# A change to a kernel

A Trainium2 kernel in raw Bass. Each change is traced through the code before it is run; then its result is given, and at the end why.

## The inputs

From the reference program:

~~~python
D_MODEL = 1024
BATCH = 1
SEQ = 1024
DEPTH = 1
CHUNK = 128
A_WIDTH = D_MODEL
A_GROUPS = 8
A_GROUP_DIM = A_WIDTH // A_GROUPS
N_HEADS = 16
HEAD_DIM = 64
B_WIDTH = N_HEADS * HEAD_DIM
DILATED_PATTERNS = ((128, 1), (512, 4), (2048, 16))
BLOCK = 128
N_BRANCHES = 2
EPS = 1e-6
NEG_INF = -1e30
IN_COLS = 3 * A_WIDTH + 4 * B_WIDTH + N_BRANCHES * D_MODEL
DEPTH_2 = 2
N_A = DEPTH_2 // 2
N_B = DEPTH_2 - N_A
EXPAND = 2
D_INNER = EXPAND * D_MODEL
SSM_HEAD_DIM = 64
SSM_HEADS = D_INNER // SSM_HEAD_DIM
N_GROUPS = 4
HEADS_PER_GROUP = SSM_HEADS // N_GROUPS
D_STATE = 128
CONV_K = 4
CONV_DIM = D_INNER + 2 * N_GROUPS * D_STATE
IN_PROJ_DIM = 2 * D_INNER + 2 * N_GROUPS * D_STATE + SSM_HEADS
DT_MIN = 0.001
DT_MAX = 0.1
SB_HEAD_DIM = 64
SB_HEADS = D_MODEL // SB_HEAD_DIM
SB_WIDTH = SB_HEADS * SB_HEAD_DIM
SB_BLOCK = 128
PLE_DIM = 256
NORM_EPS = 1e-6
_drawn_inputs = setup_inputs
def setup_inputs(seed=0):
    out = dict(first_inputs(seed))
    for name, value in second_inputs(seed + 1).items():
        if name != "x":
            out[name + "_2"] = value
    return out
def setup_inputs(seed=0):
    import zlib
    import numpy as np
    out = dict(_drawn_inputs(seed))
    spreads = {}
    factors = {'g_v': 6.271,
     'm_conv_b_2': 5.911,
     'kv_norm_2': 4.08,
     'k_norm_2': 8.0,
     's_norm_2': 4.242,
     'q_norm_2': 8.0,
     'ple_norm_2': 5.928}
    for name, (base, spread) in spreads.items():
        noise = np.random.default_rng([zlib.crc32(name.encode()), seed]).standard_normal(out[name].shape)
        drawn = base * np.exp(spread * noise) if base else spread * noise
        out[name] = __import__('jax').numpy.asarray(drawn.astype(out[name].dtype))
    for name, factor in factors.items():
        out[name] = (out[name] * factor).astype(out[name].dtype)
    return out
~~~

## The kernel

This version passes the check below. Parts that the changes do not touch are left out, as marked.

~~~python
from contextlib import ExitStack
import numpy as np
import concourse.bass as bass
from concourse import mybir
F32 = mybir.dt.float32
F32R = mybir.dt.float32r
ALU = mybir.AluOpType
ACT = mybir.ActivationFunctionType
P = 128
S = 1024
DM = 1024
KT = DM // P
# ... lines 13 to 15 left out
HEADS = 16
HD = 64
PAIRS = HEADS // 2
NEG = -1e30
GROUPS = 4
GT = 4
# ... lines 22 to 26 left out
FIRST, N_TILES = {}, 0
for _name, _n in STAGES.items():
    FIRST[_name] = N_TILES
# ... lines 30 to 32 left out
VEC, N_VEC = {}, 0
# ... lines 34 to 38 left out
class Kernel:
    def __init__(self, nc, ctx, io):
        self.nc, self.io = nc, io
        self.taken = []
        def sb(name, shape, dt=F32):
            return ctx.enter_context(nc.sbuf_tensor(name, shape, dt))
# ... lines 45 to 51 left out
        self.acc = sb("acc", [P, S])
# ... lines 53 to 57 left out
        self.w_hi = ctx.enter_context(nc.semaphore("w_hi"))
        self.w_lo = ctx.enter_context(nc.semaphore("w_lo"))
    def semaphores(self, prefix):
        def sem(name):
            self.taken.append(self.nc.alloc_semaphore(prefix + name))
            return self.taken[-1]
# ... lines 64 to 70 left out
    def load_weight(self, sp, n, s):
        sp.dma_start(self.wraw[:, s, :, :], self.io["w"][n, :, :, :]).then_inc(self.w_land[s], 16)
    def load_ahead(self, sp, stage, skip_last=False):
        n0, count = FIRST[stage], STAGES[stage]
        pairs = count // 2 - (1 if skip_last else 0)
        with sp.Fori(0, pairs) as i:
            for s in range(2):
                sp.wait_ge(self.w_lo, 2 * i + (n0 + s + 1))
                self.load_weight(sp, 2 * i + (n0 + s + 2), s)
    def split_hi(self, act, lap, s):
        act.wait_ge(self.w_land[s], 16 * lap + 16)
        act.activation(self.whi[:, s, :, :], self.wraw[:, s, :, :], ACT.Copy).then_inc(self.w_hi, 1)
    def split_lo(self, dve, lap, s):
        dve.wait_ge(self.w_hi, 2 * lap + (s + 1))
        dve.tensor_tensor(self.wlo[:, s, :, :], self.wraw[:, s, :, :],
                          self.whi[:, s, :, :].bitcast(F32), ALU.subtract).then_inc(self.w_lo, 1)
# ... lines 87 to 91 left out
    def dense(self, pe, out, s, xhi, xlo, x_ready=None):
        for k in range(KT):
            if x_ready is not None:
                pe.wait_ge(x_ready, k + 1)
            for half in range(2):
                last = self.products(pe, out[:, half * H:half * H + H], s, k, k, xhi, xlo, half,
                                     k == 0, k == KT - 1)
        return last
# ... lines 100 to 161 left out
def stage_v(K, x_sb, xhi, xlo, vN):
    nc, n0 = K.nc, FIRST["v"]
    with ExitStack() as ctx:
        sem = K.semaphores("v_")
        D = ctx.enter_context(nc.psum_tensor("v_D", [P, 2, S], F32))
        turned = ctx.enter_context(nc.psum_tensor("v_turned", [P, S], F32))
        sums = ctx.enter_context(nc.psum_tensor("v_sums", [P, H], F32))
        scaled = ctx.enter_context(nc.sbuf_tensor("v_scaled", [P, 2, S], F32))
# ... lines 170 to 172 left out
        mm, evac, gelu, vsq, vacc = sem("mm"), sem("evac"), sem("gelu"), sem("vsq"), sem("vacc")
# ... lines 174 to 287 left out
def stage_ug(K, D, xhi, xlo, vN, yhi, ylo):
    nc, io, n0 = K.nc, K.io, FIRST["ug"]
    with ExitStack() as ctx:
        sem = K.semaphores("ug_")
# ... lines 292 to 296 left out
        u, gate = K.sq[:, 0, :], K.sq[:, 1, :]
        y = K.acc[:, :]
        mm, u_scaled, g_scaled, u_gelu, g_silu = sem("mm"), sem("us"), sem("gs"), sem("gelu"), sem("silu")
        ws_land, bs_land, select_go = sem("ws_land"), sem("bs_land"), sem("select_go")
        wm_done, v_scaled, mix, biased, uy, y_done = sem("wm"), sem("vs"), sem("mix"), sem("biased"), sem("uy"), sem("y")
        y_hi, y_lo = sem("y_hi"), sem("y_lo")
        with nc.Block() as block:
# ... lines 304 to 339 left out
            def _(act):
                def group(g):
# ... lines 342 to 350 left out
                    act.activation(yhi[:, g, :], y, ACT.Copy).then_inc(y_hi, 1)
# ... lines 352 to 354 left out
            def _(dve):
# ... lines 356 to 360 left out
                def group(g, last=False):
                    gv = K.vec[:, bass.ds(g + VEC["g_v"], 1)]
                    dve.wait_ge(mm, 2 * g + 1)
# ... lines 364 to 369 left out
                    dve.scalar_tensor_tensor(m, m, gv, b, ALU.mult, ALU.add).then_inc(biased, 1)
# ... lines 371 to 375 left out
                    dve.wait_ge(mm, 2 * g + 2)
                    dve.tensor_tensor(gate, D[:, 1, :], K.R[:, :], ALU.mult).then_inc(g_scaled, 1)
                    K.split_lo(dve, g + (n0 // 2 + 1), 1)
                    dve.wait_ge(g_silu, g + 1)
                    dve.tensor_tensor(y, u, gate, ALU.mult).then_inc(y_done, 1)
                    dve.wait_ge(y_hi, g + 1)
                    dve.tensor_tensor(ylo[:, g, :], y, yhi[:, g, :].bitcast(F32), ALU.subtract).then_inc(y_lo, 1)
# ... lines 383 to 388 left out
def stage_pa(K, D, xhi, xlo, yhi, ylo, spill):
    nc, n0 = K.nc, FIRST["pa"]
    with ExitStack() as ctx:
        sem = K.semaphores("pa_")
        gate, merged = K.sq[:, 0, :], K.sq[:, 1, :]
        mm, g_scaled, g_sig, m_done, spilled = sem("mm"), sem("gs"), sem("sig"), sem("merged"), sem("spilled")
        with nc.Block() as block:
# ... lines 396 to 399 left out
            def _(pool):
                with pool.Fori(0, KT) as j:
                    pool.wait_ge(m_done, j + 2)
                    pool.dma_start(spill[j, :, :], merged).then_inc(spilled, 16)
                pool.wait_ge(spilled, 16 * KT)
            @block.tensor
            def _(pe):
                def gate_tile(j):
                    pe.wait_ge(K.w_lo, 2 * j + (n0 + 1))
                    pe.wait_ge(g_scaled, j + 1)
                    K.dense(pe, D[:, 0, :], 0, xhi, xlo).then_inc(mm, 1)
                def proj_tile(j):
                    pe.wait_ge(K.w_lo, 2 * j + (n0 + 2))
                    pe.wait_ge(m_done, j + 1)
                    K.dense(pe, D[:, 1, :], 1, yhi, ylo).then_inc(mm, 1)
                pe.sem_inc(mm, 1)
# ... lines 416 to 420 left out
            def _(act):
                def tile(j):
                    act.wait_ge(g_scaled, j + 2)
                    act.activation(gate, gate, ACT.Sigmoid).then_inc(g_sig, 1)
                    for s in range(2):
                        act.wait_ge(mm, 2 * j + s + 1)
                        K.split_hi(act, j + (n0 // 2 + 1), s)
                with act.Fori(0, KT) as j:
                    tile(j)
            @block.vector
            def _(dve):
                def tile(j):
                    dve.wait_ge(mm, 2 * j + 1)
                    dve.wait_ge(m_done, j + 1)
                    dve.tensor_tensor(gate, D[:, 0, :], K.R[:, :], ALU.mult).then_inc(g_scaled, 1)
                    K.split_lo(dve, j + (n0 // 2 + 1), 0)
                    dve.wait_ge(mm, 2 * j + 2)
                    dve.wait_ge(g_sig, j + 1)
                    if not (isinstance(j, int) and j == 0):
                        dve.wait_ge(spilled, 16 * j)
                    dve.tensor_tensor(merged, D[:, 1, :], gate, ALU.mult).then_inc(m_done, 1)
                    K.split_lo(dve, j + (n0 // 2 + 1), 1)
                for q in (g_scaled, m_done):
                    dve.sem_inc(q, 1)
                tile(0)
                with dve.Fori(1, KT) as j:
                    tile(j)
UNITS = [4, 4, 4, 3, 2, 4, 4, 3, 3, 3, 3, 2, 2, 4, 4, 3, 4, 4, 4]
N_UNITS = 4 * 2 * KT
SLOT_OF = [slot for slot, n in enumerate(UNITS) for _ in range(n)]
# ... lines 451 to 457 left out
def turns_of(slot):
    return [(u, g) for u in range(8) for g in range(U_GROUPS[u])
# ... lines 460 to 466 stand in the diff
    TK, TQ, TV, TG = range(4)
    with ExitStack() as ctx:
        sem = K.semaphores(name + "_")
        sb = lambda n, shape: ctx.enter_context(nc.sbuf_tensor(f"{name}_{n}", shape, F32))
# ... lines 471 to 475 left out
        gT, y_sb = sb("gT", [P, 2, S]), sb("y", [P, S])
        qT, kT = K.sq[:, 0, :], K.sq[:, 1, :]
# ... lines 478 to 484 left out
        vT = K.acc
# ... lines 486 to 490 left out
        dn, evac = sem("dn"), sem("evac")
        v_turn, v_hi, v_lo = sem("v_turn"), sem("v_hi"), sem("v_lo")
        qk, biased, ex = sem("qk"), sem("biased"), sem("ex")
        turn, t_hi, t_lo, pv, ri, even = sem("turn"), sem("t_hi"), sem("t_lo"), sem("pv"), sem("ri"), sem("even")
        reduce_go = sem("reduce_go")
# ... lines 496 to 502 stand in the diff
            def _(sp):
                for h in range(2):
                    sp.dma_start(bias[:, h, :], io["alibi"][h, :, :]).then_inc(b_land[h], 16)
                def pair(p):
                    for c in range(4):
# ... lines 508 to 526 stand in the diff
                    pool.wait_ge(k_hi, P_ + 1)
                    pool.sem_inc(dma_go, 1)
                    for h in range(2):
                        pool.dma_start(stack[HD - HD * h:P - HD * h, q, 2 + h, :],
                                       stack[HD * h:HD * h + HD, q, 2 + h, :]).then_inc(stacked, 16)
                def low_k(p, q):
                    pool.wait_ge(k_hi, p + 1)
                    if p > 0:
                        pool.wait_ge(even, 16 * p)
                    for h in range(2):
                        rows_h = slice(HD * h, HD * h + HD)
                        pool.tensor_tensor(k_low[rows_h, h, :], kT[rows_h, :],
                                           stack[rows_h, q, 2 + h, :].bitcast(F32), ALU.subtract).then_inc(k_lo, 1)
                        pool.wait_ge(k_lo, 2 * p + (h + 1))
                def output(p, q):
                    pool.wait_ge(y_add, 8 * p + 9)
                    pool.wait_ge(silu, p + 1)
# ... lines 544 to 556 stand in the diff
                    pool.dma_start(out[p, :, :], y_sb[:, :]).then_inc(y_left, 16)
                    pool.wait_ge(y_left, 16 * p + 16)
                    pool.sem_inc(y_free, 1)
# ... lines 560 to 562 left out
                split(0, 2)
                stack_parts(0, 0)
                low_k(0, 0)
# ... lines 566 to 575 stand in the diff
            @block.tensor
            def _(pe):
                def units(p, a, b):
                    for u in range(a, b):
                        c, half, k = u // (2 * KT), (u // KT) % 2, u % KT
                        if half == 0 and k == 0:
                            pe.wait_ge(K.w_lo, 4 * p + (n0 + c + 1))
                        if k == 0:
                            pe.wait_ge(evac, 8 * p + (2 * c + half + 1))
                        last = K.products(pe, D[:, half * H:half * H + H], c % 2, k, k, xhi, xlo, half,
                                          k == 0, k == KT - 1)
                        if k == KT - 1:
                            last.then_inc(dn, 1)
                def turn_v(p, g):
                    pe.wait_ge(evac, 8 * p + (2 * TV + g + 3))
                    if not (isinstance(p, int) and p == 0 and g == 0):
                        pe.wait_ge(v_lo, 2 * p + g)
                    for c in range(4):
                        col = (4 * g + c) * P
                        last = pe.transpose(pV[:, c * P:c * P + P], vT[:, col:col + P], K.ident[:, :])
                    last.then_inc(v_turn, 1)
                def score(p, q, r):
# ... lines 598 to 603 left out
                    for c0 in range(0, (i + 1) * P, H):
                        c1 = min(c0 + H, (i + 1) * P)
                        pe.matmul(scores[:, c0:c1], stack[:, q, h, i * P:i * P + P], stack[:, q, 2 + h, c0:c1],
                                  start=True, stop=False)
                        last = pe.matmul(scores[:, c0:c1], stack[:, q, h, i * P:i * P + P],
# ... lines 609 to 637 left out
                    last.then_inc(pv, 1)
                def pair(p, q, more):
                    u = 0
# ... lines 641 to 649 stand in the diff
                            turn_weights(p, unit, g)
                        if more and slot in (17, 18):
                            turn_v(p + 1, slot - 17)
                pe.sem_inc(pv, 2)
                pe.sem_inc(turn, 4)
                for c in range(4):
                    units(0, 16 * c, 16 * c + 16)
                for g in range(2):
                    turn_v(0, g)
# ... lines 659 to 664 stand in the diff
                    if not (isinstance(p, int) and p == 0 and c < 2):
                        act.wait_ge(dn, 8 * p + (2 * c - 2))
                    K.split_hi(act, 2 * p + (n0 // 2 + c // 2), c % 2)
# ... lines 668 to 674 left out
                def gate(p, q):
                    act.wait_ge(evac, 8 * p + 10)
                    act.activation(gT[:, q, :], gT[:, q, :], ACT.Silu).then_inc(silu, 1)
                def high(p, q, c):
                    act.wait_ge(evac, 8 * p + (2 * c + 4))
                    src, at, done = (qT, 0, q_hi) if c == TQ else (kT, 2, k_hi)
                    for h in range(2):
                        rows_h = slice(HD * h, HD * h + HD)
                        last = act.activation(stack[rows_h, q, at + h, :], src[rows_h, :], ACT.Copy)
                    last.then_inc(done, 1)
                def weights(p, r):
# ... lines 686 to 689 left out
                    act.activation(row, row, ACT.Exp, scale=-1.0,
# ... lines 691 to 703 left out
                def pair(p, q, more):
                    for slot in range(19):
# ... lines 706 to 709 left out
                        if slot < 16:
                            weights(p, slot)
                        if slot == 1:
# ... lines 713 to 727 stand in the diff
                    if more:
                        high_v(p + 1, 1 - q, 1)
                    part_y(p, 7)
# ... lines 731 to 733 left out
                high(0, 0, TQ)
# ... lines 735 to 737 left out
                for p in range(PAIRS):
                    pair(p, p % 2, p < PAIRS - 1)
            @block.vector
            def _(dve):
                def scale(p, q, c, half):
                    cols = slice(half * H, half * H + H)
                    dve.wait_ge(dn, 8 * p + (2 * c + half + 1))
                    if c == TK and not (p == 0):
                        dve.wait_ge(k_lo, 2 * p)
# ... lines 747 to 753 stand in the diff
                        dve.tensor_tensor(dst, D[:, cols], K.R[:, cols], ALU.mult).then_inc(evac, 1)
                def low_q(p, q, h):
                    dve.wait_ge(q_hi, p + 1)
                    rows_h = slice(HD * h, HD * h + HD)
                    dve.tensor_tensor(stack[HD - HD * h:P - HD * h, q, h, :], qT[rows_h, :],
                                      stack[rows_h, q, h, :].bitcast(F32), ALU.subtract).then_inc(q_lo, 1)
                def add_bias(p, r):
# ... lines 761 to 768 left out
                    dve.tensor_tensor_reduce(rows[:, ROW_AT[r]:ROW_AT[r] + n], scores[:, 0:n], bias[:, h, S - n:S],
                                             -1.0, 3e38, ALU.add, ALU.min, stat[:, r:r + 1]).then_inc(biased, 1)
# ... lines 771 to 790 left out
                def add_y(p, u):
# ... lines 792 to 796 left out
                    dve.tensor_tensor(y_sb[rows_h, 2 * P * j:2 * P * j + 2 * P], pO[rows_h, 0:2 * P],
                                      part[rows_h, :], ALU.add).then_inc(y_add, 1)
                def pair(p, q, more):
                    for slot in range(19):
                        if 1 <= slot <= 16:
                            normalise(p, slot - 1)
                        if slot in range(5, 19, 2):
                            add_y(p, slot // 2 - 2)
                        for unit, g in turns_of(slot - 1):
# ... lines 806 to 823 stand in the diff
                dve.sem_inc(biased, 1)
                dve.sem_inc(t_lo, 2)
                dve.sem_inc(y_add, 1)
                for c in range(4):
                    for half in range(2):
                        scale(0, 0, c, half)
                    if c == TQ:
                        for h in range(2):
                            low_q(0, 0, h)
                for g in range(2):
# ... lines 834 to 907 stand in the diff
        sem = K.semaphores(name + "_")
        D = ctx.enter_context(nc.psum_tensor(name + "_D", [P, 2, S], F32))
        x_hi, x_lo, mm, added, landed = sem("x_hi"), sem("x_lo"), sem("mm"), sem("added"), sem("landed")
        sq_done, acc_done = sem("sq"), sem("acc")
        src_land = [sem(f"src_land{k}") for k in range(KT // 2)]
        with nc.Block() as block:
            @block.sync
            def _(sp):
# ... lines 916 to 919 left out
                K.load_ahead(sp, name)
# ... lines 921 to 924 left out
            def _(pe):
                def tiles(i, first=False):
                    for s in range(2):
                        n = 2 * i + s
                        pe.wait_ge(K.w_lo, n + (n0 + 1))
                        if not first:
                            pe.wait_ge(added, n - 1)
                        K.dense(pe, D[:, s, :], s, xhi, xlo, x_lo if first and s == 0 else None).then_inc(mm, 1)
                tiles(0, first=True)
                with pe.Fori(1, KT // 2) as i:
                    tiles(i)
            @block.scalar
            def _(act):
# ... lines 938 to 941 left out
                def tiles(i, first=False):
                    for s in range(2):
                        n = 2 * i + s
                        act.wait_ge(mm, n + 1)
                        K.split_hi(act, i + (n0 // 2 + 1), s)
                        K.square_tile(act, K.sq[:, s, :], f_sb[:, n, :], n, added, n + 1, acc_done,
                                      first).then_inc(sq_done, 1)
# ... lines 949 to 952 left out
            def _(dve):
                def tiles(i):
                    for s in range(2):
                        n = 2 * i + s
                        dve.wait_ge(mm, n + 1)
                        dve.tensor_tensor(f_sb[:, n, :], D[:, s, :], f_sb[:, n, :], ALU.add).then_inc(added, 1)
# ... lines 959 to 973 left out
def stage_dt(K, x_sb, f_sb, xhi, xlo, dt, dte, acum, e_acum, e_end, acum_dram):
    nc, io = K.nc, K.io
    with ExitStack() as ctx:
        sem = K.semaphores("dt_")
        sb = lambda n, shape, dt=F32: ctx.enter_context(nc.sbuf_tensor("dt_" + n, shape, dt))
        D = ctx.enter_context(nc.psum_tensor("dt_D", [P, S], F32))
# ... lines 980 to 990 left out
        f_done, x_hi, x_lo, sq_done, acc_done = sem("f"), sem("x_hi"), sem("x_lo"), sem("sq"), sem("acc")
# ... lines 992 to 994 left out
        landed, h_done, l_done, mm = sem("landed"), sem("hi"), sem("lo"), sem("mm")
# ... lines 996 to 1108 left out
def stage_ssm(K, xhi, xlo, f_sb, dt, dte, acum, e_acum, e_end, acum_dram):
    nc, io, n0 = K.nc, K.io, FIRST["ssm"]
    with ExitStack() as ctx:
        sem = K.semaphores("ssm_")
        sb = lambda n, shape, dt=F32: ctx.enter_context(nc.sbuf_tensor("ssm_" + n, shape, dt))
        D = ctx.enter_context(nc.psum_tensor("ssm_D", [P, S], F32))
# ... lines 1115 to 1127 left out
        yhi = sb("yhi", [P, GT, S], F32R)
# ... lines 1129 to 1131 left out
        ylo = sb("ylo", [P, GT, S], F32R)
# ... lines 1133 to 1139 left out
        dn, evac = sem("dn"), sem("evac")
# ... lines 1141 to 1146 left out
        silu, yz, y_hi, y_lo = sem("silu"), sem("yz"), sem("y_hi"), sem("y_lo")
# ... lines 1148 to 1153 left out
        with nc.Block() as block:
# ... lines 1155 to 1179 left out
            def _(pe):
                def units(g, c, a, b):
                    for q in range(a, b):
                        half, k = q // KT, q % KT
                        if q == 0:
                            pe.wait_ge(K.w_lo, GROUP_TILES * g + (n0 + c + 1))
                        if k == 0:
                            pe.wait_ge(evac, OUTS * g + (2 * c + half + 1))
                        last = K.products(pe, D[:, half * H:half * H + H], c % 2, k, k, xhi, xlo, half,
                                          k == 0, k == KT - 1)
                        if k == KT - 1:
                            last.then_inc(dn, 1)
# ... lines 1192 to 1274 left out
            def _(act):
                def split(g, m, outs):
                    act.wait_ge(dn, OUTS * g + outs)
                    K.split_hi(act, 7 * g + (n0 // 2 + m // 2), m % 2)
                def conv_tile(c, g):
                    return (BC[:, c, :], 16 + 4 * c + g) if c < 2 else (xs[:, c - 2, :], 4 * g + (c - 2))
                def group(g):
                    for c in range(6):
                        dst, t = conv_tile(c, g)
                        act.wait_ge(evac, OUTS * g + (2 * c + 4))
                        act.activation(dst, u[:, c % 2, :], ACT.Identity,
                                       scale=K.vec[:, bass.ds(4 * t + (VEC["conv_w"] + 3), 1)],
# ... lines 1287 to 1312 left out
                    def high_y(k, cols):
                        act.sem_inc(high_go, 1)
                        return act.activation(yhi[:, k, cols], xs[:, k, cols], ACT.Copy,
                                              scale=K.vec[:, bass.ds(4 * g + (VEC["y_norm"] + k), 1)])
# ... lines 1317 to 1342 left out
            def _(dve):
                def split(g, m):
                    K.split_lo(dve, 7 * g + (n0 // 2 + m // 2), m % 2)
                def scale(g, o, dst, half):
                    cols = slice(half * H, half * H + H)
                    dve.wait_ge(dn, OUTS * g + (o + 1))
                    dve.tensor_tensor(dst[:, cols], D[:, cols], K.R[:, cols], ALU.mult).then_inc(evac, 1)
# ... lines 1350 to 1490 left out
def stage_stick(K, xhi, xlo, f_sb, f_dram, stack, out):
    nc, io = K.nc, K.io
    name = "stick"
    n0 = FIRST[name]
    TK, TV, TQ, TG = range(4)
    with ExitStack() as ctx:
        sem = K.semaphores(name + "_")
        sb = lambda n, shape: ctx.enter_context(nc.sbuf_tensor(f"{name}_{n}", shape, F32))
        ps = lambda n, cols: ctx.enter_context(nc.psum_tensor(f"{name}_{n}", [P, cols], F32))
        D = ps("D", S)
# ... lines 1501 to 1504 left out
        gT, y_sb = sb("gT", [P, 2, S]), sb("y", [P, S])
        qT = sb("qT", [P, S])
# ... lines 1507 to 1513 left out
        vT = K.acc
# ... lines 1515 to 1524 left out
        kT = K.sq[:, 0, :]
        kRaw, square, kN = K.sq[:, 0, :], K.sq[:, 1, :], K.sq[:, 1, :]
        dn, evac = sem("dn"), sem("evac")
# ... lines 1528 to 1537 left out
        f_stored, reloaded = sem("f_stored"), sem("reloaded")
        q_hi, q_lo, k_hi, k_lo, stacked = sem("q_hi"), sem("q_lo"), sem("k_hi"), sem("k_lo"), sem("stacked")
        y_left, y_free, dma_go = sem("y_left"), sem("y_free"), sem("dma_go")
        with nc.Block() as block:
# ... lines 1542 to 1561 left out
            def _(pe):
                def units(p, a, b):
                    for u in range(a, b):
                        c, half, k = u // (2 * KT), (u // KT) % 2, u % KT
                        if half == 0 and k == 0:
                            pe.wait_ge(K.w_lo, 4 * p + (n0 + c + 1))
                        if k == 0:
                            pe.wait_ge(evac, 8 * p + (2 * c + half + 1))
                        if isinstance(p, int) and p == 0 and u < KT:
                            pe.wait_ge(x_lo, k + 1)
                        last = K.products(pe, D[:, half * H:half * H + H], c % 2, k, k, xhi, xlo, half,
                                          k == 0, k == KT - 1)
                        if k == KT - 1:
                            last.then_inc(dn, 1)
# ... lines 1576 to 1690 left out
            def _(act):
                def split(p, c):
                    if not (isinstance(p, int) and p == 0 and c < 2):
                        act.wait_ge(dn, 8 * p + (2 * c - 2))
                    if not (isinstance(p, int) and p == PAIRS):
                        act.wait_ge(w_gain, 4 * p + (c + 1))
                    K.split_hi(act, 2 * p + (n0 // 2 + c // 2), c % 2)
# ... lines 1698 to 1715 left out
                def store_k(p, q, g):
                    act.wait_ge(k_back, 2 * p + (g + 1))
                    act.activation(kT[:, g * H:g * H + H], pV[:, :], ACT.Copy,
                                   scale=gains[:, 0:1]).then_inc(k_done, 1)
# ... lines 1720 to 1738 left out
                def gate(p, q):
# ... lines 1740 to 1742 left out
                def weights(p, q, r):
# ... lines 1744 to 1752 left out
                    act.activation(keep[:, r % 2, S - n:S], scores[:, 0:n], ACT.Sigmoid,
                                   scale=q_neg[:, q, col:col + 1]).then_inc(kept, 1)
                    act.activation(rows[:, ROW_AT[r]:ROW_AT[r] + n], scores[:, 0:n], ACT.Sigmoid,
                                   scale=q_pos[:, q, col:col + 1]).then_inc(sig, 1)
# ... lines 1757 to 1808 left out
            def _(dve):
                def split(p, c):
                    K.split_lo(dve, 2 * p + (n0 // 2 + c // 2), c % 2)
                def scale(p, q, c, half):
                    cols = slice(half * H, half * H + H)
                    dve.wait_ge(dn, 8 * p + (2 * c + half + 1))
                    if c == TK and not (p == 0):
                        dve.wait_ge(k_lo, 2 * p)
                    if c == TV and not (p == 0):
                        dve.wait_ge(v_turn, 2 * p)
                        dve.wait_ge(gated, p)
                    dst = {TV: vT[:, cols], TQ: qT[:, cols], TK: kRaw[:, cols], TG: gT[:, q, cols]}[c]
                    dve.tensor_tensor(dst, D[:, cols], K.R[:, cols], ALU.mult).then_inc(evac, 1)
# ... lines 1822 to 1936 left out
            def _(pool):
# ... lines 1938 to 1952 left out
                def stack_parts(p, q):
                    pool.wait_ge(k_hi, p + 1)
                    pool.sem_inc(dma_go, 1)
                    for h in range(2):
                        pool.dma_start(stack[HD - HD * h:P - HD * h, q, 2 + h, :],
                                       stack[HD * h:HD * h + HD, q, 2 + h, :]).then_inc(stacked, 16)
                def low_k(p, q):
                    pool.wait_ge(k_hi, p + 1)
                    if not (p == 0):
                        pool.wait_ge(qk, 16 * p)
                    for h in range(2):
                        rows_h = slice(HD * h, HD * h + HD)
                        pool.tensor_tensor(k_low[rows_h, h, :], kT[rows_h, :],
                                           stack[rows_h, q, 2 + h, :].bitcast(F32), ALU.subtract).then_inc(k_lo, 1)
                        pool.wait_ge(k_lo, 2 * p + (h + 1))
# ... lines 1968 to 1971 left out
                def gate(p, q):
# ... lines 1973 to 2020 left out
def weight_tiles(w):
    k, n = w.shape
    return w.reshape(k // P, P, n // P, P).transpose(2, 1, 0, 3)
def columns(v):
    return np.reshape(v, (-1, P)).T
def stage_ple(K, layer, xhi, xlo, f_sb, unused, squared, out=None):
    nc, io, name = K.nc, K.io, f"ple{layer}"
    n0 = FIRST[name]
    KP = 2
    with ExitStack() as ctx:
        sem = K.semaphores(name + "_")
        sb = lambda n, shape, dt=F32: ctx.enter_context(nc.sbuf_tensor(f"{name}_{n}", shape, dt))
        D = ctx.enter_context(nc.psum_tensor(name + "_D", [P, 2, S], F32))
# ... lines 2034 to 2037 left out
        w_hi, w_lo = sb("w_hi", [P, KT, KP, P], F32R), sb("w_lo", [P, KT, KP, P], F32R)
        gate = K.sq
# ... lines 2040 to 2042 left out
        mm, pm, scaled, sig, gated, added = sem("mm"), sem("pm"), sem("scaled"), sem("sig"), sem("gated"), sem("added")
# ... lines 2044 to 2047 left out
        with nc.Block() as block:
# ... lines 2049 to 2054 left out
            def _(pe):
                if squared:
                    K.norm_sums(pe, sums, sums_done)
                for j in range(KT):
                    s = j % 2
                    pe.wait_ge(K.w_lo, n0 + j + 1)
                    if j >= 2:
                        pe.wait_ge(added, j + 1)
                    K.dense(pe, D[:, s, :], s, xhi, xlo, x_lo if j == 0 else None).then_inc(mm, 1)
# ... lines 2064 to 2082 left out
            def _(act):
# ... lines 2084 to 2094 left out
                def tiles(i, first=False, last=False):
                    for s in range(2):
                        n = 2 * i + s
                        act.wait_ge(scaled, n + 1)
                        act.activation(gate[:, s, :], gate[:, s, :], ACT.Sigmoid).then_inc(sig, 1)
                        if not last:
                            act.wait_ge(mm, n + 1)
                            K.split_hi(act, i + (n0 // 2 + 1), s)
                        if out is None:
                            K.square_tile(act, squares[:, s, :], f_sb[:, n, :], n, added, n + 3, new_acc,
                                          first).then_inc(new_sq, 1)
# ... lines 2106 to 2110 left out
            def _(pool):
                if out is None:
                    K.sum_tiles(pool, squares, new_sq, new_acc)
                else:
                    tiles = out.rearrange("(k p) t -> k p t", p=P)
                    with pool.Fori(0, KT) as n:
# ... lines 2117 to 2120 left out
            def _(dve):
# ... lines 2122 to 2125 left out
                dve.tensor_tensor(w_lo[:, :, :, :], w_raw[:, :, :, :], w_hi[:, :, :, :].bitcast(F32),
# ... lines 2127 to 2132 left out
                def tiles(i, last=False):
                    for s in range(2):
                        n = 2 * i + s
                        dve.wait_ge(mm, n + 1)
                        dve.wait_ge(added, n + 1)
                        dve.tensor_tensor(gate[:, s, :], D[:, s, :], K.R[:, :], ALU.mult).then_inc(scaled, 1)
                        if not last:
                            K.split_lo(dve, i + (n0 // 2 + 1), s)
                        dve.wait_ge(pm, n + 1)
                        dve.wait_ge(sig, n + 1)
                        dve.tensor_tensor(gate[:, s, :], pP[:, s, :], gate[:, s, :], ALU.mult).then_inc(gated, 1)
                        dve.wait_ge(gated, n + 1)
                        dve.tensor_tensor(f_sb[:, n, :], f_sb[:, n, :], gate[:, s, :], ALU.add).then_inc(added, 1)
                with dve.Fori(0, KT // 2 - 1) as i:
                    tiles(i)
                tiles(KT // 2 - 1, last=True)
def bass_program(nc, io, out):
    with ExitStack() as ctx:
        K = Kernel(nc, ctx, io)
        def tensors(stack, *names, dt=F32):
# ... lines 2153 to 2158 stand in the diff
        ctx.callback(K.clear_semaphores)
        with ExitStack() as b1:
            with ExitStack() as shared:
                stack = shared.enter_context(nc.sbuf_tensor("stack", [P, 2, 4, S], F32R))
            f_sb, = tensors(b1, "f1")
            with ExitStack() as b2:
# ... lines 2165 to 2169 left out
                with ExitStack() as b3:
                    yhi, ylo = tensors(b3, "ya_hi", "ya_lo", dt=F32R)
                    D = b3.enter_context(nc.psum_tensor("a_D", [P, 2, S], F32))
                    stage_ug(K, D, xhi, xlo, vN, yhi, ylo)
                    stage_pa(K, D, xhi, xlo, yhi, ylo, branch_a)
# ... lines 2175 to 2183 stand in the diff
                    with ExitStack() as b4:
                        merged = f_sb
                        x1, = tensors(b4, "x1")
                        stage_residual(K, "out", merged, xhi, xlo, x1, x_dram)
# ... lines 2188 to 2190 left out
                with nc.sbuf_tensor("ple_in", [P, 4, S], F32) as unused:
                    stage_ple(K, 0, xhi, xlo, f_sb, unused, squared=False)
                K.clear_semaphores()
                stage_stick(K, xhi, xlo, f_sb, f_dram, stack, y_dram)
                with ExitStack() as b3:
                    h, = tensors(b3, "h")
                    stage_residual(K, "sout", f_sb, xhi, xlo, h, f_dram, y_dram)
                    stage_ple(K, 1, xhi, xlo, h, f_sb, squared=True, out=out)
def kernel(**inputs):
    import concourse.bacc as bacc
    from concourse.bass_utils import run_bass_kernel_spmd
    a = {k: np.asarray(v) for k, v in inputs.items()}
# ... lines 2203 to 2210 stand in the diff
        (0, channels), (channels, 2 * channels), (2 * channels, 2 * channels + state),
        (2 * channels + state, 2 * channels + 2 * state)))
    for g in range(GROUPS):
        of = slice(GT * g, GT * g + GT)
        m_out = weight_tiles(a["m_out_2"][0][GC * g:GC * g + GC]).reshape(4, 2, P, GT, P)
        weights += [b[g:g + 1], c[g:g + 1], xs[of], z[of], m_out.transpose(0, 2, 1, 3, 4).reshape(4, P, KT, P)]
    k2, v2 = weight_tiles(a["w_kv_2"]).reshape(2, 8, P, KT, P)
    q2, gate2 = weight_tiles(a["s_in_2"][0]).reshape(2, 8, P, KT, P)
    weights += [weight_tiles(a["ple_gate_2"][0]), merge(k2, v2, q2, gate2), weight_tiles(a["s_out_2"][0]),
                weight_tiles(a["ple_gate_2"][1])]
# ... lines 2221 to 2239 left out
    arrays = {
# ... lines 2241 to 2247 left out
        "w_dt": np.ascontiguousarray(weight_tiles(w_dt)[0]),
        "dt_head": np.stack([a["m_dt_bias_2"][0], a["m_A_log_2"][0]]),
# ... lines 2250 to 2259 left out
~~~

## The check

Each version is built for the chip and then run in the instruction-level simulator with its race detector on. The run must end, and the outputs must be finite and agree with the reference within bounds. A version can fail by a data race, a semaphore race, a deadlock, NaN or inf, wrong values, a read of memory that it has not written, or a refusal by the build. The simulator fills memory that was never written with NaN and refuses most reads of bytes that still belong to an earlier tile.

## Change 1, to the kernel above

~~~diff
--- before.py
+++ after.py
@@ -460,7 +460,7 @@
             if slot == 2 * u + 2 + int(g >= (U_GROUPS[u] + 1) // 2)]
 def half_done_slot(c, half):
     return SLOT_OF[(2 * c + half) * KT + KT - 1]
-def stage_attention(K, D, xhi, xlo, stack, out, y_first):
+def stage_attention(K, D, xhi, xlo, stack, out, y_first, gates):
     nc, io = K.nc, K.io
     name = "att"
     n0 = FIRST[name]
@@ -496,7 +496,7 @@
         y_part, y_add, y_out, silu = sem("y_part"), sem("y_add"), sem("y_out"), sem("silu")
         q_hi, q_lo, k_hi, k_lo, stacked = sem("q_hi"), sem("q_lo"), sem("k_hi"), sem("k_lo"), sem("stacked")
         y_left, y_free, dma_go = sem("y_left"), sem("y_free"), sem("dma_go")
-        reloaded = sem("reloaded")
+        reloaded, gates_left = sem("reloaded"), sem("gates_left")
         b_land = [sem(f"b_land{h}") for h in range(2)]
         with nc.Block() as block:
             @block.sync
@@ -508,19 +508,23 @@
                         n = 4 * p + (n0 + 4 + c)
                         sp.wait_ge(K.w_lo, n + 1)
                         K.load_weight(sp, n + 2, c % 2)
-                        if c % 2 == 1:
+                        if c % 2 == 1 and p < PAIRS - 1:
                             h = c // 2
                             sp.wait_ge(biased, 16 * p + (8 * h + 8 + 1))
                             sp.dma_start(bias[:, h, :], io["alibi"][2 * p + (2 + h), :, :]).then_inc(b_land[h], 16)
                 for c in range(4):
                     sp.wait_ge(K.w_lo, n0 + c + 1)
                     K.load_weight(sp, n0 + c + 2, c % 2)
-                for p in range(PAIRS - 1):
+                for p in range(PAIRS):
                     pair(p)
                 sp.wait_ge(qk, 16 * (PAIRS - 1))
                 sp.wait_ge(y_left, 16 * (KT // 2))
                 sp.dma_start(y_first[:, 0:KT // 2, :], out[0:KT // 2].rearrange("k p t -> p k t")).then_inc(reloaded, 16)
+                for c, tile in enumerate((kT, qT, vT[:, :], gT[:, 0, :])):
+                    sp.wait_ge(evac, 8 * PAIRS + (2 * c + 4))
+                    sp.dma_start(gates[c, :, :], tile).then_inc(gates_left, 16)
                 sp.wait_ge(reloaded, 16)
+                sp.wait_ge(gates_left, 64)
             @block.gpsimd
             def _(pool):
                 def stack_parts(P_, q):
@@ -544,13 +548,15 @@
                     pool.tensor_tensor(y_sb[:, :], y_sb[:, :], gT[:, q, :], ALU.mult).then_inc(y_out, 1)
                 def split(p, c):
                     K.split_lo(pool, 2 * p + (n0 // 2 + c // 2), c % 2)
-                def ahead(p, q):
+                def ahead(p, q, more):
                     split(p, 1)
                     split(p, 2)
-                    stack_parts(p, q)
+                    if more:
+                        stack_parts(p, q)
                     split(p, 3)
                     split(p + 1, 0)
-                    low_k(p, q)
+                    if more:
+                        low_k(p, q)
                 def store(p):
                     pool.wait_ge(y_out, p + 1)
                     pool.sem_inc(dma_go, 1)
@@ -566,10 +572,7 @@
                 split(0, 3)
                 split(1, 0)
                 for p in range(PAIRS):
-                    if p < PAIRS - 1:
-                        ahead(p + 1, (p + 1) % 2)
-                    else:
-                        split(p + 1, 1)
+                    ahead(p + 1, (p + 1) % 2, p < PAIRS - 1)
                     output(p, p % 2)
                     store(p)
                 pool.wait_ge(y_left, 16 * PAIRS)
@@ -641,9 +644,8 @@
                     for slot in range(19):
                         if slot < 16:
                             score(p, q, slot)
-                        n_units = UNITS[slot] if more else int(slot < 2 * KT)
-                        units(p + 1, u, u + n_units)
-                        u += n_units
+                        units(p + 1, u, u + UNITS[slot])
+                        u += UNITS[slot]
                         for unit, g in turns_of(slot - 1):
                             values(p, q, unit, g)
                         for unit, g in turns_of(slot):
@@ -659,6 +661,7 @@
                 pe.wait_ge(zeroed, 1)
                 for p in range(PAIRS):
                     pair(p, p % 2, p < PAIRS - 1)
+                units(PAIRS + 1, 0, 2 * KT)
             @block.scalar
             def _(act):
                 def split(p, c):
@@ -713,15 +716,15 @@
                             split(p + 1, 1)
                         if slot == 17:
                             gate(p, q)
+                        if slot == half_done_slot(0, 1) + 1:
+                            split(p + 1, 2)
+                        if slot == half_done_slot(1, 1) + 1:
+                            split(p + 1, 3)
                         if more:
-                            if slot == half_done_slot(0, 1) + 1:
-                                split(p + 1, 2)
-                            if slot == half_done_slot(1, 1) + 1:
-                                split(p + 1, 3)
                             for c in (TK, TQ):
                                 if slot == half_done_slot(c, 1) + 1:
                                     high(p + 1, 1 - q, c)
-                        if more and slot == half_done_slot(2, 1) + 1:
+                        if slot == half_done_slot(2, 1) + 1:
                             split(p + 2, 0)
                         if more and slot == 18:
                             high_v(p + 1, 1 - q, 0)
@@ -747,7 +750,7 @@
                     if c == TV and not (p == 0):
                         dve.wait_ge(v_turn, 2 * p)
                     dst = {TV: vT[:, cols], TQ: qT[:, cols], TK: kT[:, cols], TG: gT[:, q, cols]}[c]
-                    if c == TQ:
+                    if c == TQ and p < PAIRS:
                         dve.scalar_tensor_tensor(dst, D[:, cols], HD ** -0.5, K.R[:, cols],
                                                  ALU.mult, ALU.mult).then_inc(evac, 1)
                     else:
@@ -806,18 +809,18 @@
                             low_weights(p, unit, g)
                         if slot < 16:
                             add_bias(p, slot)
+                        for c in range(4):
+                            for half in range(2):
+                                if half_done_slot(c, half) + 1 == slot:
+                                    scale(p + 1, 1 - q, c, half)
                         if more:
-                            for c in range(4):
-                                for half in range(2):
-                                    if half_done_slot(c, half) + 1 == slot:
-                                        scale(p + 1, 1 - q, c, half)
                             for h in range(2):
                                 if slot == half_done_slot(TQ, 1) + 2 + h:
                                     low_q(p + 1, 1 - q, h)
                         if more and slot == 18:
                             low_v(p + 1, 1 - q, 0)
+                    scale(p + 1, 1 - q, 3, 1)
                     if more:
-                        scale(p + 1, 1 - q, 3, 1)
                         low_v(p + 1, 1 - q, 1)
                     add_y(p, 7)
                 dve.sem_inc(evac, 2)
@@ -834,74 +837,110 @@
                     low_v(0, 0, g)
                 for p in range(PAIRS):
                     pair(p, p % 2, p < PAIRS - 1)
-def stage_pb(K, D, xhi, xlo, y_dram, y, yhi, ylo, spill, merged):
-    nc, n0 = K.nc, FIRST["pb"]
+def stage_pb(K, D, xhi, xlo, y_dram, y, yhi, ylo, spill, gates, merged):
+    nc, n0 = K.nc, FIRST["pb"] + 4
+    HALF = KT // 2
     with ExitStack() as ctx:
         sem = K.semaphores("pb_")
         D2 = ctx.enter_context(nc.psum_tensor("pb_D2", [P, S], F32))
         gate, part_a = K.sq[:, 0, :], K.sq[:, 1, :]
-        y_hi, y_lo, y_land = sem("y_hi"), sem("y_lo"), [sem(f"y_land{k}") for k in range(KT // 2)]
+        loaded_gate = [K.acc[:, :], gate]
+        y_hi, y_lo, y_land = sem("y_hi"), sem("y_lo"), [sem(f"y_land{k}") for k in range(HALF)]
         mm, g_scaled, g_sig, prod, m_done, a_land = sem("mm"), sem("gs"), sem("sig"), sem("prod"), sem("merged"), sem("a_land")
+        g_land = [sem("g_land0"), sem("g_land1")]
         with nc.Block() as block:
             @block.sync
             def _(sp):
-                for k in range(KT // 2):
-                    sp.dma_start(y[:, KT // 2 + k, :], y_dram[KT // 2 + k, :, :]).then_inc(y_land[k], 16)
-                K.load_ahead(sp, "pb")
+                for k in range(HALF):
+                    sp.dma_start(y[:, HALF + k, :], y_dram[HALF + k, :, :]).then_inc(y_land[k], 16)
+                with sp.Fori(1, 7) as i:
+                    for s in range(2):
+                        sp.wait_ge(K.w_lo, 2 * i + (n0 + s - 1))
+                        K.load_weight(sp, 2 * i + (n0 + s), s)
             @block.gpsimd
             def _(pool):
-                with pool.Fori(0, KT) as j:
-                    pool.wait_ge(m_done, j + 1)
-                    pool.dma_start(part_a, spill[j, :, :]).then_inc(a_land, 16)
+                pool.dma_start(loaded_gate[0], gates[0, :, :]).then_inc(g_land[0], 16)
+                for i in range(KT):
+                    pool.wait_ge(m_done, i + 1)
+                    pool.dma_start(part_a, spill[(HALF + i) % KT, :, :]).then_inc(a_land, 16)
+                    if HALF <= i < KT - 1:
+                        pool.dma_start(loaded_gate[(i + 1) % 2], gates[i + 1 - HALF, :, :]).then_inc(g_land[(i + 1) % 2], 16)
             @block.tensor
             def _(pe):
-                def tile(j, first=False):
-                    if first:
+                def gate_tile(i):
+                    if i == 0:
                         pe.sem_inc(mm, 1)
                     else:
-                        pe.wait_ge(K.w_lo, 2 * j + (n0 + 1))
-                        pe.wait_ge(g_scaled, j)
+                        pe.wait_ge(K.w_lo, 2 * i + (n0 + 1))
+                        pe.wait_ge(g_scaled, i)
                         K.dense(pe, D[:, :], 0, xhi, xlo).then_inc(mm, 1)
-                    pe.wait_ge(K.w_lo, 2 * j + (n0 + 2))
-                    if not first:
-                        pe.wait_ge(prod, j)
-                    K.dense(pe, D2[:, :], 1, yhi, ylo, y_lo if first else None).then_inc(mm, 1)
-                tile(0, first=True)
-                with pe.Fori(1, KT) as j:
-                    tile(j)
+                def early_tile(i):
+                    pe.wait_ge(K.w_lo, 2 * i + (n0 + 2))
+                    if i >= 1:
+                        pe.wait_ge(prod, i)
+                    K.dense(pe, D2[:, :], 1, yhi, ylo, y_lo if i == 0 else None).then_inc(mm, 1)
+                def late_tile(i):
+                    pe.wait_ge(K.w_lo, n0 + HALF + i + 1)
+                    if i == HALF:
+                        pe.wait_ge(g_scaled, HALF)
+                    else:
+                        pe.wait_ge(prod, i - 1)
+                    K.dense(pe, D2[:, :] if i % 2 else D[:, :], i % 2, yhi, ylo).then_inc(mm, 1)
+                for i in range(HALF):
+                    gate_tile(i)
+                    early_tile(i)
+                for i in range(HALF, KT):
+                    late_tile(i)
             @block.scalar
             def _(act):
-                def tile(j):
-                    act.wait_ge(g_scaled, j + 1)
+                def early_tile(i):
+                    act.wait_ge(g_scaled, i + 1)
                     act.activation(gate, gate, ACT.Sigmoid).then_inc(g_sig, 1)
                     for s in range(2):
-                        act.wait_ge(mm, 2 * j + s + 1)
-                        K.split_hi(act, j + (n0 // 2 + 1), s)
+                        act.wait_ge(mm, 2 * i + s + 1)
+                        K.split_hi(act, i + (n0 // 2 + 1), s)
+                def late_tile(i):
+                    act.wait_ge(g_land[i % 2], 16 * ((i - HALF) // 2) + 16)
+                    act.activation(loaded_gate[i % 2], loaded_gate[i % 2], ACT.Sigmoid).then_inc(g_sig, 1)
+                    act.wait_ge(mm, HALF + i + 1)
+                    K.split_hi(act, n0 // 2 + HALF + (i - HALF) // 2 + 1, i % 2)
+                K.split_hi(act, n0 // 2, 1)
                 for k in range(KT):
-                    if k >= KT // 2:
-                        act.wait_ge(y_land[k - KT // 2], 16)
+                    if k >= HALF:
+                        act.wait_ge(y_land[k - HALF], 16)
                     K.tile_hi(act, yhi, y, k, None, y_hi)
-                with act.Fori(0, KT) as j:
-                    tile(j)
+                for i in range(HALF):
+                    early_tile(i)
+                for i in range(HALF, KT):
+                    late_tile(i)
             @block.vector
             def _(dve):
-                def tile(j):
-                    dve.wait_ge(mm, 2 * j + 1)
-                    dve.wait_ge(m_done, j + 1)
+                def merge_tile(i, tile, product):
+                    dve.wait_ge(g_sig, i + 1)
+                    dve.tensor_tensor(tile, product, tile, ALU.mult).then_inc(prod, 1)
+                    dve.wait_ge(prod, i + 1)
+                    dve.wait_ge(a_land, 16 * i + 16)
+                    dve.tensor_tensor(merged[:, (HALF + i) % KT, :], tile, part_a, ALU.add).then_inc(m_done, 1)
+                def early_tile(i):
+                    dve.wait_ge(mm, 2 * i + 1)
+                    dve.wait_ge(m_done, i + 1)
                     dve.tensor_tensor(gate, D[:, :], K.R[:, :], ALU.mult).then_inc(g_scaled, 1)
-                    K.split_lo(dve, j + (n0 // 2 + 1), 0)
-                    dve.wait_ge(mm, 2 * j + 2)
-                    dve.wait_ge(g_sig, j + 1)
-                    dve.tensor_tensor(gate, D2[:, :], gate, ALU.mult).then_inc(prod, 1)
-                    dve.wait_ge(prod, j + 1)
-                    dve.wait_ge(a_land, 16 * j + 16)
-                    dve.tensor_tensor(merged[:, j, :], gate, part_a, ALU.add).then_inc(m_done, 1)
-                    K.split_lo(dve, j + (n0 // 2 + 1), 1)
+                    K.split_lo(dve, i + (n0 // 2 + 1), 0)
+                    dve.wait_ge(mm, 2 * i + 2)
+                    merge_tile(i, gate, D2[:, :])
+                    K.split_lo(dve, i + (n0 // 2 + 1), 1)
+                def late_tile(i):
+                    dve.wait_ge(mm, HALF + i + 1)
+                    merge_tile(i, loaded_gate[i % 2], D2[:, :] if i % 2 else D[:, :])
+                    K.split_lo(dve, n0 // 2 + HALF + (i - HALF) // 2 + 1, i % 2)
                 dve.sem_inc(m_done, 1)
+                K.split_lo(dve, n0 // 2, 1)
                 for k in range(KT):
                     K.tile_lo(dve, ylo, yhi, y, k, None, y_hi, y_lo)
-                with dve.Fori(0, KT) as j:
-                    tile(j)
+                for i in range(HALF):
+                    early_tile(i)
+                for i in range(HALF, KT):
+                    late_tile(i)
 def stage_residual(K, name, src, xhi, xlo, f_sb, x_dram, src_dram=None):
     nc, n0 = K.nc, FIRST[name]
     with ExitStack() as ctx:
@@ -2153,6 +2192,7 @@
             return [stack.enter_context(nc.sbuf_tensor(n, [P, KT, S], dt)) for n in names]
         branch_a = nc.dram_tensor("branch_a", (KT, P, S), F32, kind="Internal").ap()
         y_dram = nc.dram_tensor("y_b", (KT, P, S), F32, kind="Internal").ap()
+        gates = nc.dram_tensor("gates", (4, P, S), F32, kind="Internal").ap()
         f_dram = nc.dram_tensor("f_copy", (P, KT, S), F32, kind="Internal").ap()
         acum_dram = nc.dram_tensor("acum_rows", (NC, SH, P), F32, kind="Internal").ap()
         x_dram = io["xT"].rearrange("(k p) t -> p k t", p=P)
@@ -2175,9 +2215,9 @@
                 y = f_sb
                 with ExitStack() as b3:
                     D = b3.enter_context(nc.psum_tensor("b_D", [P, S], F32))
-                    stage_attention(K, D, xhi, xlo, stack, y_dram, y)
+                    stage_attention(K, D, xhi, xlo, stack, y_dram, y, gates)
                     yhi, ylo = tensors(b3, "yb_hi", "yb_lo", dt=F32R)
-                    stage_pb(K, D, xhi, xlo, y_dram, y, yhi, ylo, branch_a, y)
+                    stage_pb(K, D, xhi, xlo, y_dram, y, yhi, ylo, branch_a, gates, y)
                 with ExitStack() as b3:
                     heads = [b3.enter_context(nc.sbuf_tensor("heads_" + n, [P, NC * SH], F32))
                              for n in ("dt", "dte", "acum", "e_acum", "e_end")]
@@ -2203,8 +2243,9 @@
     def merge(*xs):
         return np.stack(xs, 1).reshape(-1, P, KT, P)
     u, v, gate, q, k, val, b_gate, g_a, g_b = weight_tiles(a["w_in"][0]).reshape(9, 8, P, KT, P)
+    proj_b = weight_tiles(a["w_proj_b"][0])
     weights = [v, merge(u, gate), merge(g_a, weight_tiles(a["w_proj_a"][0])), merge(k, q, val, b_gate),
-               merge(g_b, weight_tiles(a["w_proj_b"][0])), weight_tiles(a["w_out"][0])]
+               g_b[0:4], merge(g_b[4:8], proj_b[4:8]), proj_b[0:4], weight_tiles(a["w_out"][0])]
     m_in = a["m_in_2"][0]
     channels, state = GROUPS * GC, GROUPS * P
     z, xs, b, c = (weight_tiles(m_in[:, i:j]) for i, j in (
~~~

### Trace

1. The hunks, in order.
 - `stage_attention` takes `gates`, and semaphore `gates_left` is added.
 - SP runs 8 pairs, skips the bias load at p=7, and stores kT, qT, vT and gT[:,0] to DRAM `gates`.
 - Pool: `ahead(8, 0, False)` does four low splits without stack_parts or low_k.
 - PE: full UNITS in the last pair, then `units(PAIRS + 1, 0, 2 * KT)` into D.
 - ACT: splits (8,2), (8,3) and (9,0) are added.
 - DVE: scales of "pair 8" are added, with no HD factor.
 - `stage_pb` is rewritten: n0 is 4 higher, four early tiles, four late tiles, K.acc as a second gate buffer, and `g_land[2]`.
 - `bass_program` adds DRAM `gates` (4,P,S). The host reorders the pb weights.

2. Weight order. Write A for attention's first tile, so pb's block starts at A+32. Host order is g_b[0:4] at A+32..35, then g_b[4],proj[4],...,g_b[7],proj[7] at A+36..43, then proj[0:4] at A+44..47. That is 4+8+4 = 16 tiles, the old count, so later stages keep their indices. Pair 8 with c=0..3 uses A+32..35. pb's n0 is A+36.

3. Loads and slots. Attention's start-up loop loads A+2..A+5, and pair p loads 4p+A+6+c. At p=7 that is A+34..A+37, the last after `w_lo` >= A+36, so slot 1's tile A+35 is already split. pb's `Fori(1, 7)` at i=1, s=0 waits n0+1 and loads n0+2; at i=6, s=1 it waits n0+12 and loads n0+13 = A+49. Old `load_ahead` ended at (A+32)+17 = A+49. The two agree.

4. High splits. Does ACT overwrite a `whi` slot in use? `split(8,2)` waits dn 66 and `split(8,3)` 68. `split(9,0)` waits 8*9-2 = 70, when tile (8,2), the previous user of slot 0, is finished. UNITS accumulate as 4,8,12,15,17,21,25,28,31,34,37,39,41,45,49,52,56,60,64; units 15, 31 and 47 end in slots 3, 9 and 14, so the splits sit in slots 4, 10 and 15. The lap for (9,0) is 18+A/2, which is tile A+36. Right.

5. Low splits on Pool. `ahead(8,...)` gives (8,1),(8,2),(8,3),(9,0), bringing `w_lo` to A+37. PE needs A+33+c for pair 8 and A+37 for `units(9)`. Could Pool block PE? Pool reaches `ahead(8)` after `store(6)`, as in earlier pairs, and its waits are only on `w_hi` from ACT's slots 1, 4, 10 and 15. `output(7)` comes after and waits for `y_add`, which no split needs. No cycle appears.

6. dn and evac. evac starts at 2. Scales of pairs 0..8 number 72, so the end value is 74. PE in pair 8, c=3, half=1 waits 72, met by 70 scales, the one two back in the same bank. `units(9)` waits 73 and 74, the latter met by `scale(8,0,3,1)` placed after the slot loop. That scale waits dn 72, given by unit 63 in slot 18. The D banks are therefore emptied before reuse, and the chain ends.

7. Does a pair-8 scale destroy something still read?
 - kT: waits `k_lo` >= 16, i.e. all eight low_k pairs; each follows `k_hi`, so the ACT read is over too.
 - qT: the last readers are `high(7,1,TQ)` and `low_q(7)`. low_q waits `q_hi`, so the ACT read is over, and increments `q_lo`; the order of its own read before the scale rests on PE's wait for `q_lo` in `score`, in lines left out, ahead of the pair-8 units whose `dn` the scale waits for.
 - vT: waits `v_turn` >= 16, all turns of pairs 0..7.
 - gT[:,0]: last read by Pool's `output(6)`. No TG wait is printed in `scale`. `y_free` follows `store(6)`; the start of `add_y` is left out, but y_sb itself is single and must be free before add_y(7,0) writes it at slot 5. The TG scales come at slots 17 and 19. Pair 7's own scale into gT[:,1] relied on the same order, and the new write is the next trip of that pattern. This rests on the omitted `add_y` wait.

8. Gate stores. They wait evac 64+2c+4 = 68, 70, 72, 74. With base 2 these mean both halves of c are written. After them no printed line writes these four tiles: `high`, `low_q`, `low_k` and the turns are under `more`, and `gate(7,1)` touches gT[:,1]. Four DMAs share `gates_left`, yet only the full 64 is waited for, so the shared-count trap (16 reached by mixed completions) does not arise. DRAM data and source reads are finished before SP leaves. The names are k, q, v, g at indices 0..3, matching g_b[0..3].

9. Does `y_first` clash with `stack`? f1 is allocated after `shared` closes and can lie on `stack`. The reload fills four tiles, half 0, after qk 112 (pair 6's scores). Writers of stack half 0 for a pair 8 would be high, stack_parts and low_q; all three remain under `more`. No new writer.

10. Scaling values. `if c == TQ and p < PAIRS` keeps HD ** -0.5 off g_b[1]; the others multiply D by R. pb's late tiles apply Sigmoid without R. The value is applied once.

11. pb's entry. D holds g_b[4] in both banks, from `units(9)`; its early_tile(0) on DVE waits mm 1 from `pe.sem_inc(mm, 1)`, and no new write of D precedes. Tile n0+1 is split by `K.split_hi(act, n0 // 2, 1)` and `split_lo`, which waits w_hi n0+2: n0+1 from attention plus one. PE's first early_tile waits w_lo n0+2, so it is fed.

12. pb's early trips. At i=0 mm goes 1, 2; at i=3, 7, 8. ACT splits n0+2+2i+s after mm 2i+s+1, the end of the old slot user. gate_tile(i) waits g_scaled i and early D2 waits prod i. Both protect the banks. The last early split is n0+9.

13. pb's late trips. PE uses tile n0+4+i: i=4 is n0+8, slot 0, bank pair D, after g_scaled 4; i=5 is D2 after prod 4 (early 3's read); i=6 is D after prod 5; i=7 is D2 after prod 6. mm is 9..12, matching `HALF + i + 1`. Splits at i=4..7 are n0+10, 11, 12, 13, each in the slot just freed. PE i=6 needs w_lo n0+11, which DVE gives in late 4. The total ends with both tiles of the next stage split, as before.

14. Gate buffers. gates[0] goes to K.acc at once; K.acc's store was waited for in step 8. Pool at i=4 has m_done >= 5 (1 seed + 4 merges), so early 3 has finished with `gate`, and gates[1] lands there. i=5: m_done 6, merge 4 done, K.acc reused for gates[2]. i=6: m_done 7, gates[3] into `gate`. ACT waits 16,16,32,32 on semaphores 0,1,0,1, each with one DMA in flight. Is the second DMA after one wait unordered? Pool issues it after the first from the same sequencer, whose wait precedes both, and DMA engines themselves hold no waits.

15. Merge. `(HALF + i) % KT` gives 4,5,6,7,0,1,2,3 for both spill and merged, with proj and gate in the same order. merged aliases y, but PE's `early_tile(0)` waits for `y_lo` up to 8 before the mm 2 that DVE waits for ahead of the first merge, so all eight `tile_lo` calls, each after `y_hi`, are complete by then. part_a is refilled after m_done i+1 and read after a_land 16i+16. The product takes one PSUM operand, legal for VectorE. The `prod` wait covers the same-engine read.

16. Space and semaphores: no SBUF or PSUM tensor is added. Three semaphores are added; the total cannot be formed, since allocations are left out.

17. No fault follows from the printed lines. The riskiest access is the pair-8 scale into gT[:,0], ordered through y_sb's release before `add_y(7, 0)`; next is the reload of `gate` at i=4, closed by `pool.wait_ge(m_done, i + 1)`. Remaining doubt lies in omitted aliases and the semaphore total. The forecast is a pass.

Verdict before the run: it passes the check (chance of passing: 86 in 100).

### Result

The version passed the check. It also gave the right result on a Trainium2 chip.

## Why change 1 passed

A near version failed with a semaphore race:

~~~text
SemaphoreRace: Pool (I-8989) increments semaphore 198:pb_g_land from 32 to 48 and is not ordered after Activation (I-9609)'s wait for it >= 32, which can be met by Pool (I-8986) (incremented it to 32) and also by this update: on hardware the wait may pass after either.
~~~

From that version to this one:

~~~diff
--- before.py
+++ after.py
@@ -848,5 +848,5 @@
         y_hi, y_lo, y_land = sem("y_hi"), sem("y_lo"), [sem(f"y_land{k}") for k in range(HALF)]
         mm, g_scaled, g_sig, prod, m_done, a_land = sem("mm"), sem("gs"), sem("sig"), sem("prod"), sem("merged"), sem("a_land")
-        g_land = sem("g_land")
+        g_land = [sem("g_land0"), sem("g_land1")]
         with nc.Block() as block:
             @block.sync
@@ -860,10 +860,10 @@
             @block.gpsimd
             def _(pool):
-                pool.dma_start(loaded_gate[0], gates[0, :, :]).then_inc(g_land, 16)
+                pool.dma_start(loaded_gate[0], gates[0, :, :]).then_inc(g_land[0], 16)
                 for i in range(KT):
                     pool.wait_ge(m_done, i + 1)
                     pool.dma_start(part_a, spill[(HALF + i) % KT, :, :]).then_inc(a_land, 16)
                     if HALF <= i < KT - 1:
-                        pool.dma_start(loaded_gate[(i + 1) % 2], gates[i + 1 - HALF, :, :]).then_inc(g_land, 16)
+                        pool.dma_start(loaded_gate[(i + 1) % 2], gates[i + 1 - HALF, :, :]).then_inc(g_land[(i + 1) % 2], 16)
             @block.tensor
             def _(pe):
@@ -901,5 +901,5 @@
                         K.split_hi(act, i + (n0 // 2 + 1), s)
                 def late_tile(i):
-                    act.wait_ge(g_land, 16 * (i - HALF) + 16)
+                    act.wait_ge(g_land[i % 2], 16 * ((i - HALF) // 2) + 16)
                     act.activation(loaded_gate[i % 2], loaded_gate[i % 2], ACT.Sigmoid).then_inc(g_sig, 1)
                     act.wait_ge(mm, HALF + i + 1)
~~~

The weakest place is the pair of late gate loads in `stage_pb`. Pool issues gates[1] at i=4 and gates[2] at i=5, the second after `pool.wait_ge(m_done, i + 1)` with value 6, which only shows that merge 4 is done. ACT's wait for gates[1] need not have passed.

In the near version both DMAs raised `g_land`: 16, 32, 48, 64. ACT's wait for 32 in `late_tile(5)` could be met by parts of each. The message says this: I-8986 brings it to 32 (by the counts, gates[1]) and I-8989 takes it from 32 to 48 (gates[2]), unordered with I-9609's wait.

Now g_land[0] carries gates[0] and [2], and g_land[1] carries gates[1] and [3]. The load of gates[2] follows `m_done` 6, hence merge 4, hence `g_sig` 5, hence ACT's passed wait for g_land[0] >= 16. The load of gates[3] follows `m_done` 7, `g_sig` 6 and the wait for g_land[1] >= 16. Each semaphore has one DMA in flight.

The message shows a case of the rule that the Trainium skill (DMA) gives: DMAs in flight together must not share a semaphore while a wait that counts only some of them may still be open. The four stores on `gates_left` share one safely, since only 64 is waited for. The near version on a chip is not run.

The trace in hindsight. The forecast was right. Step 14 decided it, with waits 16, 16, 32, 32 and "one DMA in flight" correct, but it closed on "whose wait precedes both". That is false: gates[0] is issued before any `m_done` wait, and gates[2] is ordered by `m_done` 6 through `g_sig` 5. Sequencer issue order alone would equally have excused the near version.

Step 4's "units 15, 31 and 47 end in slots 3, 9 and 14" is false for 15: slots 0 to 3 hold units 0 to 14, so it ends in slot 4 and the splits sit in slots 5, 10, 15. Step 5 repeats "1, 4, 10 and 15".

Step 7's "This rests on the omitted `add_y` wait" is false: `store(6)` waits `y_out` before Pool's `split(8, 3)`, which PE's wait for A+36 needs.

The pass settles step 16's semaphore total.

To carry over. When a change makes DMAs alternate between two buffers, check for each load that the consumer's wait for the previous load on the same semaphore is ordered before it, or that the increments which that wait counts are. Issue order on the queue does not give this; use one semaphore per buffer where two loads can be in flight.
